# A change to a kernel

A Trainium2 kernel in raw Bass. Each change is traced through the code before it is run; then its result is given, and at the end why.

## The inputs

From the reference program:

~~~python
D_MODEL = 1024
BATCH = 1
SEQ = 512
DEPTH = 1
CHUNK = 64
QBLK = 128
A_QBLK = CHUNK
HEAD_DIM = 64
A_HEADS = 8
A_DIM = A_HEADS * HEAD_DIM
IDX_HEADS = 8
IDX_DIM = 64
TOPK_MAX = 256
B_HEADS = 8
B_DIM = B_HEADS * HEAD_DIM
C_HEADS = 4
C_HEAD_DIM = 128
C_DIM = C_HEADS * C_HEAD_DIM
N_MEM = 256
N_BRANCH = 3
D_FF = ((8 * D_MODEL // 3 + 255) // 256) * 256
REL_BUCKETS = 32
REL_MAX_DIST = 128
EPS = 1e-6
SPLIT_SIZES = (A_DIM, A_DIM, A_DIM, IDX_HEADS * IDX_DIM, IDX_DIM, IDX_HEADS,
               B_DIM, B_DIM, B_DIM, C_DIM, N_BRANCH * D_MODEL)
N_IN = sum(SPLIT_SIZES)
DEPTH_2 = 2
N_A = DEPTH_2 // 2
N_B = DEPTH_2 - N_A
PLE_DIM = 256
ROPE_THETA = 10000.0
A_HEADS_2 = 4
A_DQK = 128
A_DV = 256
A_QK = A_HEADS_2 * A_DQK
A_VW = A_HEADS_2 * A_DV
A_CONV = 4
A_CHUNK = 64
A_COLS = 2 * A_QK + 3 * A_VW + 2 * A_HEADS_2
B_KV_HEADS = 4
B_HD = 128
DILATED_GROUPS = ((128, 1), (512, 4), (2048, 16))
B_GROUPS = len(DILATED_GROUPS)
B_QW = B_GROUPS * B_KV_HEADS * B_HD
def setup_inputs(seed=0):
    out = dict(first_inputs(seed))
    for name, value in second_inputs(seed + 1).items():
        if name != "x":
            out[name + "_2"] = value
    return out
def setup_inputs(seed=0):
    import zlib
    import numpy as np
    out = dict(_drawn_inputs(seed))
    spreads = {}
    factors = {'b_gate': 8.0,
     'g_mem': 8.0,
     'g_mix_post': 3.319,
     'g_ffn_pre': 3.147,
     'g_ffn_post': 4.719,
     'hnorm_a_2': 3.598,
     'norm_kv_2': 8.0,
     'knorm_2': 8.0,
     'norm_b_2': 8.0,
     'qnorm_b_2': 8.0,
     'ple_norm_2': 7.307}
    for name, (base, spread) in spreads.items():
        noise = np.random.default_rng([zlib.crc32(name.encode()), seed]).standard_normal(out[name].shape)
        drawn = base * np.exp(spread * noise) if base else spread * noise
        out[name] = __import__('jax').numpy.asarray(drawn.astype(out[name].dtype))
    for name, factor in factors.items():
        out[name] = (out[name] * factor).astype(out[name].dtype)
    return out
~~~

## The kernel

This version passes the check below. Parts that the changes do not touch are left out, as marked.

~~~python
from contextlib import ExitStack
import math
import numpy as np
import concourse.bass as bass
from concourse import mybir
F32 = mybir.dt.float32
F32R = mybir.dt.float32r
ALU = mybir.AluOpType
ACT = mybir.ActivationFunctionType
AX_X = mybir.AxisListType.X
ds = bass.ds
P = 128
S = 512
NT = S // P
D = 1024
KD = D // P
SLAB = 2048
HALF = 512
# ... lines 19 to 29 left out
C_BQ, C_BV, C_CQ, C_GATE = 2120, 3144, 3656, 4168
STAGES = [("mk", 2), ("mv", 2), ("cq", 2), ("ik", 1), ("iq", 2), ("aqk", 4), ("av", 2), ("bqk", 4),
          ("bv", 2), ("gate", 24), ("wout", 4), ("ffn_in", NF), ("ffn_out", NF // 2),
# ... lines 33 to 39 stand in the diff
    g = a = v = 0
    for name, n in STAGES:
        BASE[name], EV_A[name], EV_V[name] = g, a, v
        da, dv = SHARES.get(name, (n, n))
# ... lines 44 to 54 left out
NORMS = {n: i for i, n in enumerate(["mem", "x", "post", "ffn", "fpost", "a2", "g0", "kv3", "g1"])}
# ... lines 56 to 60 left out
SEAMS = {"ffnA": "ffn_in", "a2A": "gt2"}
# ... lines 62 to 82 left out
def constants():
# ... lines 84 to 99 left out
    rope = np.stack([np.cos(ang), np.sin(ang)], 1).astype(np.float32)
# ... lines 101 to 106 left out
    return {"c_sq": sq.reshape(P, -1), "c_onehot": onehot, "c_rope": rope, "c_dil": dil}
# ... lines 108 to 112 left out
BESIDE_A = [("bqk", s, 8 * s, 8) for s in range(4)]
SCORE_STEPS = [6, 7, 8, 9, 10, 11, 14, 15, 16, 17, 18, 19]
IK_W = 72
def in_step(beside, step):
    return [(stage, s, b, k) for stage, s, first, steps in beside for b in range(2) for k in range(KD)
            if first + (KD * b + k) * steps // (2 * KD) == step]
def slabs_begun(beside, step):
# ... lines 120 to 125 stand in the diff
    return 2 if j < 6 else 0
def word_of(u):
# ... lines 128 to 130 left out
def over_slabs(eng, stage, body, first=0, count=None, unroll=2):
# ... lines 132 to 143 left out
def _program(nc, A, ctx):
    SB0 = 16512
    ARENA = 115
    def place(name, kib, words, dtype=F32, parts=P):
        return nc.alloc_sbuf_tensor_at(name, [parts, words], dtype, offset=SB0 + int(kib * 1024))
    def arena(name, kib, words, dtype=F32, parts=P):
        return place(name, ARENA + kib, words, dtype, parts)
    def sem(name):
        return ctx.enter_context(nc.semaphore(name))
# ... lines 153 to 161 left out
    rope = place("rope", 104.5, NT * 128)
    gain_row = place("gain_row", 108.5, D)
# ... lines 164 to 190 left out
    ROW = NT * D
# ... lines 192 to 200 left out
    mkT, mv = arena("mkT", 64, 4 * N_MEM), arena("mv", 68, 2 * HALF)
    iqT, ikT = arena("iqT", 16, 4 * S), arena("ikT", 24, S)
# ... lines 203 to 209 stand in the diff
    sp_raw, sp_hi, sp_lo = arena("sp_raw", 77, PACK), arena("sp_hi", 87, PACK, F32R), arena("sp_lo", 58, PACK, F32R)
    sums_r = place("sums_r", 103.5, 2 * P, F32R)
    aqk_hi, aqk_lo = arena("aqk_hi", 32, 8 * S, F32R), place("aqk_lo", 0, 8 * S, F32R)
# ... lines 213 to 220 left out
    probT = [place(f"probT{a}", 99.5 + 2 * a, S) for a in range(2)]
    early_logits, early_up = (place(n, 99.5 + 2 * a, S) for a, n in enumerate(("early_logits", "early_up")))
# ... lines 223 to 232 left out
    o2, z2 = arena("o2", 33, ROW), arena("z2", 49, ROW)
# ... lines 234 to 248 left out
    q3 = [arena(f"q3{g}", 48 + 8 * g, NT * HALF) for g in range(3)]
# ... lines 250 to 256 left out
    k3R = place("k3_residues", 101.5, 4 * S)
# ... lines 258 to 261 left out
    w_own, w_other, w_gap, w_factor = ([arena(f"{n}{x}", 90 + x + 0.125 * i, 32) for x in range(2)] for i, n in enumerate(("own", "other", "gap", "factor")))
    w_joint, w_part, w_share = ([arena(f"{n}{x}", 90.5 + x + 0.0625 * i, 16) for x in range(2)] for i, n in enumerate(("joint", "part", "share")))
    prob3T = [place(f"prob3T{a}", k, S) for a, k in enumerate((80, 82, 86))]
    prob_y = place("prob_y", 84, S)
    y3_hi, y3_lo = place("y3_hi", 64, 4 * S, F32R), place("y3_lo", 72, 4 * S, F32R)
    banks = ctx.enter_context(nc.psum_tensor("banks", [P, 8, 512], F32))
# ... lines 268 to 273 left out
    ld_vec, ld_const, ld_ident, ld_vec0 = sem("ld_vec"), sem("ld_const"), sem("ld_identity"), sem("ld_first_vec")
    first_rows, first_half_hi = sem("first_rows_loaded"), sem("first_halves_hi")
    root_diag_made, root_row, mk_scaled = sem("root_diagonal_made"), sem("root_row_made"), sem("mk_scaled")
# ... lines 277 to 282 stand in the diff
    ev_a, ev_v = sem("emptied_by_scalar"), sem("emptied_by_vector")
    raw_init = sem("raw_init")
    t_done, t_hi, t_lo = sem("transposed"), sem("transposed_hi"), sem("transposed_lo")
# ... lines 286 to 291 left out
    at_log, at_neg, at_exp, at_norm = sem("logits"), sem("logits_negated"), sem("exponents"), sem("probs")
# ... lines 293 to 298 left out
    st_z, st_ln, st_sp, st_r, st_a, st_am, st_pv, st_hi, st_lo = (sem(n) for n in (
        "stick_z", "stick_ln", "stick_sp", "stick_r", "stick_a", "stick_masked", "stick_pv", "stick_hi", "stick_lo"))
# ... lines 301 to 324 left out
    def wait_tile(eng, stage, t, c=0):
        if t < NT - 1:
            eng.wait_ge(tile_done, (NT - 1) * (GROUP_NO[stage] + c) + t + 1)
        else:
            eng.wait_ge(slab_used, BASE[stage] + COUNT[stage] // GROUPS[stage] * (c + 1))
# ... lines 330 to 342 left out
    def stat_at(buf, u, s):
        x, far_unit, h, i = unit_of(u)
        at_ = 4 * (4 * far_unit + i) + 2 * s + h % 2
        return buf[x][:, at_:at_ + 1]
    def share_at(h, far_unit, i):
        at_ = 2 * (4 * far_unit + i) + h % 2
# ... lines 349 to 357 left out
    def _(sp):
        first = slot_of(raw, 0).rearrange("p (k c) -> p k c", k=KD)
        def first_slab(k0, n, loaded):
            sp.dma_start(first[:, k0:k0 + n], A["w_mem_kv"][k0 * P:(k0 + n) * P, 0:256].rearrange("(k p) c -> p k c", p=P)).then_inc(loaded, 16)
        sp.dma_start(sq[:, 0:P], A["c_sq"][:, 0:P]).then_inc(ld_ident, 16)
        first_slab(0, 4, first_rows)
        for t in range(2):
            sp.dma_start(mem_rows[:, t * D:(t + 1) * D], A["mem"][t * P:(t + 1) * P, :]).then_inc(ld_mem[t], 16)
        first_slab(4, 2, slab_in[0])
        first_slab(6, 2, slab_in[0])
        def load(stage, pieces, first=0, count=None, unroll=2):
            def body(i, s, j):
                g, slot, _ = at(BASE[stage], i, s, unroll)
                if BASE[stage] + s >= 2:
                    sp.wait_ge(lo_made, g - 1)
                for dst, src in pieces(slot, s, j):
                    sp.dma_start(dst, src).then_inc(slab_in[slot], 16)
            over_slabs(sp, stage, body, first, count, unroll)
        def columns(w, c0, rows=D, width=256):
# ... lines 377 to 382 left out
        def load_wide(stage, w, order=(0, 1, 2)):
            per = COUNT[stage] // WIDE[stage]
            for s in range(COUNT[stage]):
# ... lines 386 to 388 left out
                sp.wait_ge(lo_made, g - 1)
                for q in (0, 2):
                    sp.dma_start(dst[:, q:q + 2], w[row + q * P:row + (q + 2) * P, HALF * c:HALF * (c + 1)].rearrange("(k p) c -> p k c", p=P)
# ... lines 392 to 401 left out
        for row, v in ((40, A["norm_b_2"]), (48, A["ple_norm_2"][0]), (56, A["ple_norm_2"][1]), (V_BGATE, A["b_gate"])):
            sp.dma_start(vec_rows[row:row + v.shape[0] // P, :], v.rearrange("(k p) -> k p", p=P)).then_inc(ld_vec, 16)
        for t in (0, 2):
            sp.dma_start(R3[:, t:t + 2], A["x"][t * P:(t + 2) * P, :].rearrange("(t p) d -> p t d", p=P)).then_inc(ld_x[t // 2], 16)
            if t == 0:
                load("mv", columns(A["w_mem_kv"], HALF), 0, 1)
        sp.dma_start(sq[:, P:], A["c_sq"][:, P:]).then_inc(ld_const, 16)
# ... lines 409 to 411 left out
        load("iq", columns(w_in, C_IQ))
        load("aqk", columns(w_in, C_AQ))
# ... lines 414 to 419 stand in the diff
                branch, col0 = s % 3, (2 * i + s // 3) * P
                up = A[("w_up_a", "w_up_b", "w_up_c")[branch]]
                sp.wait_ge(lo_made, g - 1)
                sp.dma_start(slot_of(raw, slot, KD * P).rearrange("p (k c) -> p k c", k=KD),
                             w_in[:, ds(C_GATE + branch * D + col0, P)].rearrange("(k p) c -> p k c", p=P)).then_inc(slab_in[slot], 16)
                sp.dma_start(slot_of(raw, slot, 12 * P)[:, KD * P:].rearrange("p (k c) -> p k c", k=4),
                             up[:, ds(col0, P)].rearrange("(k p) c -> p k c", p=P)).then_inc(slab_in[slot], 16)
        load("wout", full_rows(A["w_out"]))
# ... lines 428 to 431 left out
        load("ffn_out", full_rows(A["w_ffn_out"]))
# ... lines 433 to 436 left out
        load("gt2", gate_pieces)
        load("qk2", columns(A["w_in_a_2"], 0))
        load_wide("v2", A["w_in_a_2"][:, 1024:2048])
        load_wide("o2", A["w_in_a_2"][:, 2048:3072])
        load_wide("z2", A["w_in_a_2"][:, 3072:4096])
# ... lines 442 to 446 left out
        sp.wait_ge(ev_a, EV_A["kv3"] + 2)
        sp.wait_ge(ev_v, EV_V["kv3"] + 6)
        sp.dma_start(v_scratch.ap().rearrange("(t p) f -> p t f", p=P), v3[:].rearrange("p (t f) -> p t f", t=NT)).then_inc(v_out, 16)
        load("z3", columns(A["w_in_b_2"], 3 * HALF))
        sp.wait_ge(v_out, 16)
        sp.wait_ge(rp_T, 12)
        sp.dma_start(v3R[:], v_scratch.ap().rearrange("(j c) f -> j (c f)", c=4)).then_inc(v_in, 16)
        load_wide("wout3", A["w_out_b_2"])
        def statistics(x):
            sp.wait_ge(dl_exp, 16 * (x + 1))
            sp.dma_start(near_scratch[x].ap().rearrange("(t p) w -> p t w", p=P), w_own[x][:, 0:16].rearrange("p (t w) -> p t w", t=NT)).then_inc(st_out, 16)
            sp.dma_start(far_scratch[x].ap().rearrange("(j c) w -> j (c w)", c=4), w_own[x][:, 16:32]).then_inc(st_out, 16)
            sp.wait_ge(st_out, 32 * (x + 1))
            sp.dma_start(w_other[x][:, 0:16].rearrange("p (t w) -> p t w", t=NT), far_scratch[x].ap().rearrange("(t p) w -> p t w", p=P)).then_inc(st_in, 16)
            sp.dma_start(w_other[x][:, 16:32], near_scratch[x].ap().rearrange("(j c) w -> j (c w)", c=4)).then_inc(st_in, 16)
# ... lines 462 to 465 left out
        for c in range(2):
            for t in range(NT):
                sp.wait_ge(r_cols, 8 + 4 * c + t + 1)
                sp.dma_start(A["out"][t * P:(t + 1) * P, HALF * c:HALF * (c + 1)], R3[:, t, HALF * c:HALF * (c + 1)]).then_inc(out_done, 16)
        sp.wait_ge(out_done, 128)
    @block.gpsimd
    def _(pool):
        pool.memset(half_neg[:], -0.5).then_inc(raw_init, 1)
        def split_lo(g0, g1):
            def one(g, slot):
                pool.wait_ge(hi_made, g + 1)
                pool.tensor_tensor(slot_of(w_lo, slot), slot_of(raw, slot), slot_of(w_hi, slot).bitcast(F32),
                                   ALU.subtract).then_inc(lo_made, 1)
# ... lines 479 to 634 left out
    def _(pe):
        def mm(out, lhsT, rhs, start, stop, **kw):
            return pe.matmul(out, lhsT, rhs, start=start, stop=stop, **kw)
# ... lines 638 to 641 left out
        def transposes(name, rows, tiles, tok_tiles=NT, first=0, first_tile=0):
# ... lines 643 to 663 left out
        def wait_slab(stage, i, s, j, unroll=2, whole=True):
# ... lines 665 to 673 left out
        def transposed_ahead(name, rows, tok_tiles=NT, begun=False):
# ... lines 675 to 689 left out
        def in_quarters(stage, s, ready=None):
# ... lines 691 to 699 left out
        def gemm_T(stage, x_hi, x_lo, kt=KD, tok=S, first=0, count=None, after=None, whole=True):
# ... lines 701 to 712 left out
        def gemm_wide(stage, c, x_hi, x_lo, half, kt=KD, ready=None, bank_free=None, between=None, after_tile=None):
            per = kt // 4
            for s in range(per):
# ... lines 716 to 720 left out
                for t in range(NT):
                    if s == 0 and bank_free is not None:
                        bank_free(t)
                    for k in range(4 * s, 4 * s + 4):
                        if t == 0 and ready is not None:
                            ready(k)
                        at_ = slice(k * S + t * P, k * S + (t + 1) * P)
# ... lines 728 to 736 left out
        def gemm_rows(stage, x_hi, x_lo, kt=KD, tok=S, width=256, first=0, count=None, after=None, between=None, whole=True, begun=0):
            def body(i, s, j, ready=None):
# ... lines 739 to 741 left out
                tiles = tok // P
                order = [(t, k) for t in range(tiles) for k in range(kt)] if tok == S else [(t, k) for k in range(kt) for t in range(tiles)]
                for t, k in order[begun:]:
# ... lines 745 to 747 left out
                    at_ = slice(k * tok + t * P, k * tok + (t + 1) * P)
# ... lines 749 to 820 left out
        U_C, U_A, U_D = 0, 16, 48
        for step in range(16 + LAG_OUT):
# ... lines 823 to 846 left out
            for j, pair, t in score_pairs(step):
# ... lines 848 to 851 left out
                for b in range(2):
                    rows = slice(64 * b, 64 * b + 64)
                    mm(banks[:, score_bank(j) + b, 0:(t + 1) * P], iqT[rows, pair * S + t * P:pair * S + (t + 1) * P],
                       ikT[rows, 0:(t + 1) * P], True, True).then_inc(x_mm, 1)
# ... lines 856 to 861 left out
        def pair_logits(n):
            pe.wait_ge(at_neg, U_A + n)
            passes = ((aqk_hi, aqk_hi), (aqk_hi, aqk_lo), (aqk_lo, aqk_hi))
            for no, (queries, keys) in enumerate(passes):
                for m in (n, n + 1):
                    h, t = head_and_tile(m)
                    rows = slice(64 * (m % 2), 64 * (m % 2) + 64)
# ... lines 869 to 871 left out
                    if no == 2:
                        ins.then_inc(at_log, 1)
        def pair_outputs(n):
            pe.wait_ge(at_trc, U_A + n + 2)
            if n == 0:
                pe.wait_ge(ev_a, EV_A["bqk"])
                pe.wait_ge(ev_v, EV_V["bqk"])
# ... lines 879 to 893 left out
        for step in range(32 + LAG_OUT):
# ... lines 895 to 917 left out
        def gate_slab(i, s):
            slot = wait_slab("gate", i, s, s + 6 * i, 6)
            gate_logits(slot, 2 * slot, 0, KD)
            gate_up(slot, 2 * slot + 1, s, 0, 4).then_inc(slab_used, 1)
        EARLY = BASE["gate"] % 2
        def early_products(first, stop):
            for n in range(first, stop):
# ... lines 925 to 931 left out
                else:
# ... lines 933 to 935 left out
                    if n == KD + 3:
                        ins.then_inc(slab_used, 1)
# ... lines 938 to 947 stand in the diff
                off = (kt - jt) * P
                ins = mm(stick_tiles(h)[jt][:, off:], sums_r[:, 0:P] if jt == kt else sums_r[:, P:2 * P],
                         part[:, TILE_AT[kt]:TILE_AT[kt] + TILE_N[kt]], False, part is sp_lo and kt == NT - 1, skip_group_check=True)
            return ins
        def stick_pair(p):
# ... lines 953 to 955 left out
            for kt in range(NT):
                for b in range(2):
                    h = 2 * p + b
                    ins = mm(banks[64 * b:64 * b + 64, 0, kt * P:], bv[:, kt * HALF + h * 64:kt * HALF + (h + 1) * 64],
                             stick_a[h % 4][:, TILE_AT[kt]:TILE_AT[kt] + TILE_N[kt]], kt == 0, kt == NT - 1, skip_group_check=True)
# ... lines 961 to 971 left out
        for step in range(1, 8 + 2):
# ... lines 973 to 1008 left out
        gate_up(1 - EARLY, 0, 1, 0, 4).then_inc(slab_used, 1)
        pe.wait_ge(lo_made, BASE["gate"] + 3)
        gate_logits(EARLY, 2 * EARLY, 0, KD)
        gate_up(EARLY, 2 * EARLY + 1, 2, 0, 4).then_inc(slab_used, 1)
# ... lines 1013 to 1017 left out
        def gemm_whole(stage, x_hi, x_lo, ready=None, ahead_of_last=None):
# ... lines 1019 to 1024 left out
            for s, products in turns:
# ... lines 1026 to 1028 left out
                for q, t in products:
# ... lines 1030 to 1038 left out
                    at_ = slice(k * S + t * P, k * S + (t + 1) * P)
# ... lines 1040 to 1056 left out
        def by_halves(name, slabs):
            for half, t0 in (("A", 0), ("B", 2)):
# ... lines 1059 to 1062 left out
                for n, (bank, blocks, weights_of, made) in enumerate(slabs):
                    for b, k in [(b, k) for k0 in (0, 4) for b in range(blocks) for k in range(k0, k0 + 4)]:
# ... lines 1065 to 1070 left out
                        at_ = slice(k * S + c.start, k * S + c.stop)
# ... lines 1072 to 1121 left out
        gemm_wide("z2", 1, h_hi, h_lo, 1, after_tile={(0, 0): gate_columns, (1, 2): lambda: head_logits(0)})
        for step in range(1, 4 + 1):
# ... lines 1124 to 1151 left out
        def gated_addition(g_name, gate_stage, plain_stage, p_hi, p_lo, between=None):
            def rows_ahead(first, count):
                for k in range(first, first + count):
                    bank = transposed_bank(g_name, k)
# ... lines 1156 to 1178 left out
                  bank_free=lambda t: pe.wait_ge(t_lo, TR["kv3"] + t + 1), after_tile={(0, 2): columns_1})
        gemm_wide("kv3", 1, hk_hi, hk_lo, 1, between=normalised_0, after_tile={(1, 1): normalised_1})
        def rope_transposes(group):
            half = (group + 1) % 2
# ... lines 1183 to 1216 left out
        def pair_of_logits(pair):
            bank = logit_bank(pair)
# ... lines 1219 to 1257 left out
        def turned(group):
# ... lines 1259 to 1262 left out
            bank = 4 + group % 2
# ... lines 1264 to 1270 left out
        def head_outputs(group):
# ... lines 1272 to 1287 left out
            else:
                if h == 0:
                    pe.wait_ge(v_in, 16)
                rows = out.rearrange("p (j c) -> p j c", c=4)
# ... lines 1292 to 1297 left out
        def head_products(k, tiles):
            pe.wait_ge(lo_made, g + 1)
            pe.wait_ge(at_lo, 8 + k + 1)
            for t in tiles:
                at_ = slice(k * S + t * P, k * S + (t + 1) * P)
# ... lines 1303 to 1331 left out
    def _(act):
# ... lines 1333 to 1336 left out
        for rows, v in ((slice(V_CONV, V_CONV + 16), A["conv_a_2"][0:2]), (slice(V_CONV + 16, V_HEAD), A["conv_a_2"][2:4])):
# ... lines 1338 to 1344 left out
        def split_hi(i, stage, s, unroll=2):
            if BASE[stage] + s + 1 >= SLABS:
                return
            g, slot, turn = at(BASE[stage], i, s + 1, unroll)
            words = {BASE["ik"]: KD * IK_W, BASE["gt2"]: KD * P}.get(BASE[stage] + s + 1, SLAB)
            act.wait_ge(slab_in[slot], 32 * (turn + 1))
            if BASE[stage] + s + 1 >= 2:
                act.wait_ge(slab_used, g - 1)
            act.activation(slot_of(w_hi, slot, words), slot_of(raw, slot, words), ACT.Copy).then_inc(hi_made, 1)
        def each_slab(stage, empty, first=0, count=None, unroll=2, split_first=True):
# ... lines 1355 to 1366 left out
        def to_T(dst, tok=S, scale=1.0, shift=0):
            def empty(i, s, j, slot):
                act.activation(dst[:, ds((2 * j + shift) * tok, tok)], banks[:, 2 * slot, 0:tok], ACT.Copy, scale=scale).then_inc(ev_a, 1)
            return empty
        def to_rows(dst, width, tiles=NT):
            rows = dst[:].rearrange("p (t d) -> p t d", d=width)
# ... lines 1373 to 1380 left out
        def sigmoid_rows(dst):
            rows = dst[:].rearrange("p (t d) -> p t d", d=D)
# ... lines 1383 to 1388 left out
        def squares(norm, t, src):
            act.activation(junk[:], src, ACT.Square, scale=D ** -0.5, accum_out=sum_at(norm, t)).then_inc(n_sq, 1)
# ... lines 1391 to 1396 left out
        def split_group(stage, c, split_first=True):
# ... lines 1398 to 1401 left out
        def sigmoid_group(stage, c, half, dst):
            for t in range(NT):
                wait_tile(act, stage, t, c)
                act.activation(dst[:, t * D + 512 * c:t * D + 512 * c + 512], banks[:, 4 * half + t, :], ACT.Sigmoid).then_inc(ev_a, 1)
        def load_p(layer):
            act.dma_start((p_rows, p_rows2)[layer][:].rearrange("p (t d) -> p t d", t=NT), A["p_2"][layer].rearrange("(t p) d -> p t d", p=P)).then_inc(ld_p, 16)
        def half_hi(name, gain, first, tiles):
            c = slice(0, 256) if name[-1] == "A" else slice(256, 512)
            for k in range(first, tiles):
                act.wait_ge(t_done, TR[name] + k + 1)
                act.activation(h_hi[:, k * S + c.start:k * S + c.stop], banks[:, transposed_bank(name, k), c], ACT.Copy,
                               scale=col[:, gain + k:gain + k + 1]).then_inc(t_hi, 1)
        def transposed_hi(name, tiles, gain, dst, tok=S, first=0):
            for k in range(first, tiles):
                n = TR[name] + k
                act.wait_ge(t_done, n + 1)
                scale = 1.0 if gain is None else col[:, gain + k:gain + k + 1]
                act.activation(dst[:, k * tok:(k + 1) * tok], banks[:, transposed_bank(name, k), 0:tok], ACT.Copy, scale=scale).then_inc(t_hi, 1)
# ... lines 1420 to 1423 left out
        def copy_probs(u, dst, n, tr=None):
# ... lines 1425 to 1427 left out
            act.activation(dst[:, 0:n], banks[:, 6, 0:n], ACT.Copy).then_inc(at_trc, 1)
        U_C, U_A, U_D = 0, 16, 48
        def first_halves(stage, s):
            g = BASE[stage] + s
            at_ = (g % 2) * SLAB
            if g >= 2:
                act.wait_ge(slab_used, g - 1)
# ... lines 1435 to 1438 left out
            act.activation(w_hi[:, at_:at_ + SLAB // 2], raw[:, at_:at_ + SLAB // 2], ACT.Copy).then_inc(first_half_hi, 1)
            if g:
                act.activation(w_hi[:, at_ + SLAB // 2:at_ + SLAB], raw[:, at_ + SLAB // 2:at_ + SLAB], ACT.Copy).then_inc(hi_made, 1)
# ... lines 1442 to 1445 left out
        act.activation(w_hi[:, SLAB // 2:SLAB], raw[:, SLAB // 2:SLAB], ACT.Copy).then_inc(hi_made, 1)
# ... lines 1447 to 1457 left out
        act.wait_ge(slab_used, BASE["mk"] + 2)
        to_T(mkT, N_MEM)(0, 1, 1, (BASE["mk"] + 1) % 2)
# ... lines 1460 to 1463 left out
        act.wait_ge(slab_used, BASE["mv"] + 1)
# ... lines 1465 to 1467 left out
        split_hi(0, "mv", 1)
        act.wait_ge(col_made, 4)
        transposed_hi("x", 4, V_GAIN["x"], h_hi)
        transposed_hi("x", KD, V_GAIN["x"], h_hi, first=4)
        act.wait_ge(slab_used, BASE["mv"] + 2)
# ... lines 1473 to 1480 stand in the diff
            for stage, s in slabs_finished(slabs, step):
                act.wait_ge(slab_used, BASE[stage] + s + 1)
                empty[stage, s](0, s, s, (BASE[stage] + s) % 2)
            for stage, s in slabs_begun(slabs, step):
                split_hi(0, stage, s)
        def index_keys(i, s, j, slot):
            act.activation(ikT[0:64, :], banks[0:64, 2 * slot, :], ACT.Copy)
            act.activation(ikT[64:128, :], banks[0:64, 2 * slot, :], ACT.Copy).then_inc(ev_a, 1)
        def index_relus(step):
            for j, pair, t in score_pairs(step):
# ... lines 1491 to 1493 left out
                for b in range(2):
                    at_ = 2 * (j % 2) + b
                    act.activation(relu[:, at_ * S:at_ * S + (t + 1) * P], banks[:, score_bank(j) + b, 0:(t + 1) * P], ACT.Relu,
                                   scale=0.125).then_inc(x_relu, 1)
        def selected_hi(i, s, j, slot):
            for b in range(2):
                ins = act.activation(aqk_hi[:, ds((2 * j + b) * S, S)], banks[:, 2 * slot + b, :], ACT.Copy,
                                     scale=0.125 if s < 2 else 1.0)
            ins.then_inc(ev_a, 1)
        each_slab("ik", index_keys)
        empty_c = {("iq", 0): to_T(iqT), ("iq", 1): to_T(iqT), ("aqk", 0): selected_hi}
        for step in range(16 + LAG_OUT):
# ... lines 1506 to 1511 left out
            if (step - LAG_OUT) % 4 == 3 and step >= LAG_OUT:
                h = (step - LAG_OUT) // 4
                act.wait_ge(at_out, U_C + 4 * h + 4)
                act.activation(yc_hi[:, h * S:(h + 1) * S], banks[:, 7, :], ACT.Copy).then_inc(at_hi, 1)
            beside(BESIDE_C, step, empty_c)
        index_relus(15 + LAG_OUT)
        beside(BESIDE_C, 16 + LAG_OUT, empty_c)
        act.wait_ge(x_acc, 24)
        act.wait_ge(bias_out, 16)
        act.dma_start(bias[:].rearrange("p (h j) -> p h j", h=8), bass.AP(scratch, 1, [[1, P], [SPAN, 8], [1, S]])).then_inc(ld_bias, 16)
# ... lines 1522 to 1528 stand in the diff
                copy_probs(u, probT[u % 2], (head_and_tile(step - LAG_T)[1] + 1) * P)
            if step < 32:
                exponents(U_A + step, prob[(U_A + step) % 4], (head_and_tile(step)[1] + 1) * P)
            if (step - LAG_OUT) % 8 == 7 and step >= LAG_OUT:
# ... lines 1533 to 1539 stand in the diff
        def chained(ins):
            links[0] += 1
            ins.then_inc(chain_a, 1)
            return links[0]
        for step in range(8 + 2):
            if step < 8:
# ... lines 1546 to 1550 left out
                for n, c in enumerate((LATER, FIRST)):
                    act.wait_ge(st_z, 2 * step + n + 1)
                    made.append(chained(act.activation(e[:, c], z[:, c], ACT.Abs)))
                for n, c in enumerate((LATER, FIRST)):
                    act.wait_ge(chain_a, made[n])
                    made[n] = chained(act.activation(e[:, c], e[:, c], ACT.Exp, scale=-1.0))
            if step == 5:
                act.wait_ge(early_gate_done, 1)
                act.activation(early_logits[:], banks[:, 1, :], ACT.Copy).then_inc(early_out, 1)
            if step == 7:
                act.wait_ge(slab_used, BASE["gate"] + 1)
                act.activation(early_up[:], banks[:, 1, :], ACT.Copy).then_inc(early_out, 1)
            for n, c in enumerate((LATER, FIRST)):
# ... lines 1564 to 1568 left out
                    act.wait_ge(st_r, 2 * h + n + 1)
                    act.activation(stick_a[h % 4][:, c], flat[:, stick_at(h) + c.start:stick_at(h) + c.stop], ACT.Exp).then_inc(st_a, 1)
# ... lines 1571 to 1576 stand in the diff
                pair = (step - 3) // 2
                if pair == 3:
                    split_hi(0, "gate", 1, 6)
                act.wait_ge(st_pv, pair + 1)
# ... lines 1581 to 1587 stand in the diff
            act.wait_ge(ev_v, EV_V["gate"] + j - 1)
            ft = 2 * i + s // 3
            act.activation(gate[slot][:], banks[:, 2 * slot, :] if logits is None else logits, ACT.Sigmoid,
                           bias=col[:, ds(V_BGATE + KD * (s % 3) + ft, 1)]).then_inc(ev_a, 1)
        def gate_slab(i, s, split=True, logits=None):
            if split:
                split_hi(i, "gate", s, 6)
            g, slot, _ = at(BASE["gate"], i, s, 6)
            act.wait_ge(slab_used, g + 1)
            gate_of(i, s, s + 6 * i, slot, logits)
        act.wait_ge(early_out, 1)
        gate_slab(0, 0, False, early_logits[:])
        gate_slab(0, 1, False, banks[:, 1, :])
# ... lines 1601 to 1606 stand in the diff
        def scaled_rows(norm, first):
            act.wait_ge(n_rs, PRE_ROOTS[norm])
            for t in range(first, NT):
                m = NT * NORMS[norm] + t
                act.activation(xs[:, t * D:(t + 1) * D], R3[:, t], ACT.Copy, scale=rstd[:, m:m + 1]).then_inc(n_xs_act, 1)
        def projection_squares(stage, post, pre, name, split_first, split_second):
            def projected(t):
                wait_tile(act, stage, t)
                act.activation(junk[:], flat[:, 1024 * t:1024 * t + 1024], ACT.Square, scale=D ** -0.5,
                               accum_out=sum_at(post, t)).then_inc(n_sq, 1)
                act.wait_ge(n_sq, squares_no(post, t, False))
            def updated(t):
                act.wait_ge(r_tile, NT * (stage == "ffn_out") + t + 1)
                act.activation(junk[:], R3[:, t], ACT.Square, scale=D ** -0.5, accum_out=sum_at(pre, t)).then_inc(n_sq, 1)
# ... lines 1621 to 1639 left out
        act.dma_start(gain_row[:], A["g_ffn_post"].partition_broadcast(P)).then_inc(ld_gain, 16)
# ... lines 1641 to 1644 left out
        for s in range(2):
            act.wait_ge(slab_used, BASE["ffn_in"] + s + 1)
# ... lines 1647 to 1652 left out
        act.wait_ge(ev_v, EV_V["gt2"])
        act.dma_start(gain_row[:, 0:P], A["knorm_2"].partition_broadcast(P)).then_inc(ld_gain, 16)
        act.dma_start(gain_row[:, P:2 * P], A["qnorm_b_2"].partition_broadcast(P)).then_inc(ld_gain, 16)
# ... lines 1656 to 1660 left out
        act.wait_ge(slab_used, BASE["qk2"])
# ... lines 1662 to 1673 left out
        for c in range(2):
            split_group("v2", c, c > 0)
            for t in (0, 2):
                wait_tile(act, "v2", t, c)
                act.activation(rows_v[:, t, 2 * c:2 * c + 2, 0:256], banks[:, 4 * (1 - c) + t, :].rearrange("p (h c) -> p h c", h=2),
                               ACT.Copy).then_inc(ev_a, 1)
# ... lines 1680 to 1685 left out
        for h in range(4):
            act.dma_start(m_all[h][:], row_scratch.ap()[h].partition_broadcast(P)).then_inc(row_in, 16)
# ... lines 1688 to 1702 left out
        act.wait_ge(slab_used, BASE["wout2"])
        load_p(0)
        for step in range(4 + 2):
# ... lines 1706 to 1760 left out
        def rope_squares(group):
            stage, c = ("kv3", 0) if group == 0 else ("q3", group - 1)
            half = 0 if group == 0 else (group + 1) % 2
            for t in range(NT):
                wait_tile(act, stage, t, c)
                m = NT * NORMS["kv3"] + t
                act.activation(rope_sq[:, t * HALF:(t + 1) * HALF], banks[:, 4 * half + t, :], ACT.Square,
                               scale=rstd[:, m:m + 1] if group == 0 else 1.0).then_inc(rp_sq, 1)
# ... lines 1769 to 1777 left out
        def rope_copies(group):
            half = (group + 1) % 2
# ... lines 1780 to 1815 left out
            wait_tile(act, "kv3", t, 1)
# ... lines 1817 to 1858 left out
    def _(dve):
# ... lines 1860 to 1864 left out
        def each_slab(stage, empty, first=0, count=None):
# ... lines 1866 to 1870 left out
        def to_T(dst, tok=S, scale=1.0):
            def empty(i, s, j, slot):
                dve.tensor_scalar(dst[:, ds((2 * j + 1) * tok, tok)], banks[:, 2 * slot + 1, 0:tok], scale, None, ALU.mult).then_inc(ev_v, 1)
            return empty
        def to_rows(dst, width, tiles=NT):
            rows = dst[:].rearrange("p (t d) -> p t d", d=width)
# ... lines 1877 to 1891 left out
        def mean_squares(norm, tiles=NT, first=0):
# ... lines 1893 to 1906 left out
        def scaled_rows(norm, root_no, src, dst, tiles=NT):
# ... lines 1908 to 1910 left out
        def half_lo(name, gain, first, tiles):
            c = slice(0, 256) if name[-1] == "A" else slice(256, 512)
            for k in range(first, tiles):
                at_ = slice(k * S + c.start, k * S + c.stop)
# ... lines 1915 to 1917 left out
        def transposed_lo(name, tiles, gain, hi, lo, tok=S, first=0):
            for k in range(first, tiles):
                n = TR[name] + k
                dve.wait_ge(t_hi, n + 1)
                scale = 1.0 if gain is None else col[:, gain + k:gain + k + 1]
# ... lines 1923 to 1932 left out
        U_C, U_A, U_D = 0, 16, 48
# ... lines 1934 to 1961 left out
        def beside(slabs, step, empty):
            for stage, s in slabs_finished(slabs, step):
                dve.wait_ge(slab_used, BASE[stage] + s + 1)
                empty[stage, s](0, s, s, (BASE[stage] + s) % 2)
# ... lines 1966 to 1969 left out
        def index_sums(step):
            for j, pair, t in score_pairs(step):
                for b in range(2):
                    h, at_ = 2 * pair + b, 2 * (j % 2) + b
# ... lines 1974 to 1990 left out
        for step in range(16 + LAG_OUT):
            index_sums(step - 2)
            if step < 16:
                u = U_C + step
                dve.wait_ge(at_log, u + 1)
# ... lines 1996 to 2008 left out
        for step in (14, 15):
# ... lines 2010 to 2020 left out
        def select(n):
            rnd, phase, t = n // 6, n // 3 % 2, 1 + n % 3
            c = slice(ROW_AT[t], ROW_AT[t] + (t + 1) * P)
# ... lines 2024 to 2033 left out
        for n, (stage, s, empty) in enumerate(to_empty):
# ... lines 2035 to 2037 left out
            if n_now == n_select:
                dve.wait_ge(selected, n_select)
                for t in range(1, NT):
                    ins = dve.tensor_scalar(score_row(t), work[:, ROW_AT[t]:ROW_AT[t] + (t + 1) * P], TAKEN, NEG, ALU.not_equal, ALU.mult)
# ... lines 2042 to 2048 stand in the diff
                n = (t + 1) * P
                dve.wait_ge(at_log, u + 1)
                dve.wait_ge(at_tr, u - 3)
                dve.wait_ge(offset_made, step + 1)
                dve.tensor_tensor_reduce(out=prob[u % 4][:, 0:n], in0=banks[:, 4 + u % 2, 0:n], in1=offset[step % 2][:, 0:n], scale=-1.0,
                                         scalar=3.0e38, op0=ALU.add, op1=ALU.min,
                                         accum_out=negmax[:, word_of(u):word_of(u) + 1]).then_inc(at_neg, 1)
            if 1 <= step <= 32:
                normalise(U_A + step - 1, prob[(U_A + step - 1) % 4], (head_and_tile(step - 1)[1] + 1) * P)
# ... lines 2058 to 2064 stand in the diff
            for n, c in enumerate((LATER, FIRST)) if step < 8 else ():
                at_z = stick_at(step)
                dve.wait_ge(st_ln, 2 * step + n + 1)
# ... lines 2068 to 2083 left out
                dve.tensor_tensor(sp_lo[:, c], sp_raw[:, c], sp_hi[:, c].bitcast(F32), ALU.subtract).then_inc(st_sl, 1)
            if step == 0:
                dve.wait_ge(slab_used, BASE["bv"] + 2)
                to_rows(bv, HALF)(0, 1, 1, (BASE["bv"] + 1) % 2)
            if step >= 3 and step % 2 == 1:
                pair = (step - 3) // 2
                dve.wait_ge(st_hi, pair + 1)
                dve.tensor_tensor(yb_lo[:, pair * S:(pair + 1) * S], banks[:, 0, :], yb_hi[:, pair * S:(pair + 1) * S].bitcast(F32),
                                  ALU.subtract).then_inc(st_lo, 1)
        def gated(i, s, up=None):
# ... lines 2094 to 2102 left out
            if branch == 2:
# ... lines 2104 to 2106 left out
                dve.tensor_tensor(lo, summed[:], hi.bitcast(F32), ALU.subtract).then_inc(lo_merged, 1)
# ... lines 2108 to 2116 left out
        def projection(stage, post, pre, gains_loaded, tiles_before, name):
            dve.wait_ge(ld_gain, gains_loaded)
# ... lines 2119 to 2123 left out
            def pre_mean(t, tiles=1):
                dve.wait_ge(n_sq, squares_no(post, t + tiles - 1, True))
# ... lines 2126 to 2187 left out
        for s in range(COUNT["qk2"]):
            slot = (BASE["qk2"] + s) % 2
            dve.wait_ge(slab_used, BASE["qk2"] + s + 1)
            for b in range(2):
                f, bank, acc = 2 * s + b, banks[:, 2 * slot + b, :], conv[b]
# ... lines 2193 to 2239 left out
        for step in range(4 + 2):
# ... lines 2241 to 2300 left out
        def rope_tables(gain):
# ... lines 2302 to 2304 left out
            for half in range(2):
                cos, sin = cos_sin[:, :, 0, :], cos_sin[:, :, 1, :]
                own, other = (gains[:, s, :].unsqueeze(1).broadcast_to([P, NT, 64]) for s in (half, 1 - half))
# ... lines 2308 to 2311 left out
        def rope_rows(group):
            dst = k3 if group == 0 else q3[group - 1]
            half = 0 if group == 0 else (group + 1) % 2
            for t in range(NT):
                bank, turned = banks[:, 4 * half + t, :], rope_u[t % 2]
# ... lines 2317 to 2337 left out
            wait_tile(dve, "kv3", t, 1)
            dve.tensor_scalar(v3[:, t * HALF:(t + 1) * HALF], banks[:, 4 + t, :], root_of("kv3", t), None, ALU.mult).then_inc(ev_v, 1)
# ... lines 2340 to 2466 left out
~~~

## The check

Each version is built for the chip and then run in the instruction-level simulator with its race detector on. The run must end, and the outputs must be finite and agree with the reference within bounds. A version can fail by a data race, a semaphore race, a deadlock, NaN or inf, wrong values, a read of memory that it has not written, or a refusal by the build. The simulator fills memory that was never written with NaN and refuses most reads of bytes that still belong to an earlier tile.

## Change 1, to the kernel above

~~~diff
--- before.py
+++ after.py
@@ -33,7 +33,7 @@
           ("gt2", 1), ("qk2", 4), ("v2", 4), ("o2", 4), ("z2", 4), ("wout2", 4), ("pp0", 1), ("pg0", 4),
           ("kv3", 4), ("q3", 6), ("z3", 2), ("wout3", 2), ("pp1", 1), ("pg1", 4)]
 WHOLE = ("wout", "ffn_out", "pp0", "pp1")
-SHARES = {"wout": (0, 1), "ffn_out": (0, 1), "pp0": (4, 4), "pp1": (4, 4), "gt2": (0, 1), "o2": (8, 0), "z2": (8, 8), "kv3": (2, 6), "q3": (0, 12), "pg0": (8, 0),
+SHARES = {"bqk": (0, 4), "wout": (0, 1), "ffn_out": (0, 1), "pp0": (4, 4), "pp1": (4, 4), "gt2": (0, 1), "o2": (8, 0), "z2": (8, 8), "kv3": (2, 6), "q3": (0, 12), "pg0": (8, 0),
           "pg1": (8, 0), "wout2": (0, 8), "wout3": (0, 8)}
 BASE, EV_A, EV_V, COUNT = {}, {}, {}, dict(STAGES)
 def _number_stages():
@@ -120,6 +120,10 @@
     return [p[:2] for p in in_step(beside, step - 1) if p[2:] == (0, 0)]
 def slabs_finished(beside, step):
     return [p[:2] for p in in_step(beside, step - 1) if p[2:] == (1, KD - 1)]
+def query_block(h):
+    return h // 2 + 4 * (h % 2)
+def stick_parts(step):
+    return [(n // 2, n % 2) for n in range(8) if 8 * (n // 2 + 1) + n % 2 == step]
 def score_pairs(step):
     return [(j, j // 3, 1 + j % 3) for j, at_step in enumerate(SCORE_STEPS) if at_step == step]
 def score_bank(j):
@@ -203,7 +207,11 @@
     relu = arena("relu", 74, 4 * S)
     iw_row = arena("iw_row", 26, S, parts=8)
     masks, work = arena("masks", 48, PACK), arena("work", 53, PACK)
-    bqkT = arena("bqkT", 16, 8 * S)
+    q_stack = arena("q_stack", 16, 8 * S, F32R)
+    k_twice_hi = [[place(f"k_twice_hi{x}{b}", k, S, F32R) for b, k in enumerate(at_)] for x, at_ in enumerate(((0, 2), (4, 12)))]
+    k_twice_lo = [[place(f"k_twice_lo{x}{b}", k, S, F32R) for b, k in enumerate(at_)] for x, at_ in enumerate(((8, 10), (104.5, 106.5)))]
+    k_late_hi = [place(f"k_late_hi{x}", k, S, F32R) for x, k in enumerate((6, 14))]
+    k_late_lo = [place(f"k_late_lo{x}", k, S, F32R) for x, k in enumerate((108.5, 110.5))]
     yb_hi, yb_lo = arena("yb_hi", 16, 4 * S, F32R), arena("yb_lo", 24, 4 * S, F32R)
     bv = arena("bv", 64, NT * HALF)
     stick_a = [arena(f"stick_a{n}", k, PACK) for n, k in enumerate((72, 82, 48, 53))]
@@ -277,6 +285,7 @@
     ld_x, ld_mem = [sem("ld_x0"), sem("ld_x1")], [sem("ld_mem0"), sem("ld_mem1")]
     ld_onehot, bias_out, ld_bias, ld_gain, ld_p = (sem(n) for n in ("ld_onehot", "bias_out", "ld_bias", "ld_gain", "ld_p"))
     ld_gates, ld_late, x_again = sem("ld_gates"), sem("ld_late"), sem("x_loaded_again")
+    stick_hi_made, k_twice = sem("stick_hi_made"), [sem(f"keys_twice{n}") for n in range(3)]
     row_out, row_in = sem("stabiliser_row_out"), sem("stabiliser_rows_in")
     slab_in = [sem("slab_in0"), sem("slab_in1")]
     hi_made, lo_made, slab_used = sem("hi_made"), sem("lo_made"), sem("slab_used")
@@ -414,6 +423,12 @@
         load("av", columns(w_in, C_AV))
         load("bqk", columns(w_in, C_BQ))
         load("bv", columns(w_in, C_BV))
+        sp.wait_ge(stick_hi_made, 6)
+        sp.wait_ge(ev_v, EV_V["bqk"] + 3)
+        for x in range(2):
+            for tiles in (k_twice_hi[x], k_twice_lo[x]):
+                sp.dma_start(tiles[0][64:128, :].bitcast(F32), tiles[0][0:64, :].bitcast(F32)).then_inc(k_twice[0], 16)
+                sp.dma_start(tiles[1][0:64, :].bitcast(F32), tiles[1][64:128, :].bitcast(F32)).then_inc(k_twice[0], 16)
         with sp.Fori(0, KD // 2) as i:
             for s in range(6):
                 g, slot, _ = at(BASE["gate"], i, s, 6)
@@ -938,10 +953,13 @@
         def stick_tiles(h):
             return [flat[:, stick_at(h) + TILE_AT[kt]:stick_at(h) + TILE_AT[kt] + TILE_N[kt]] for kt in range(NT)]
         def stick_z_mm(h, tiles):
-            rows = slice(64 * (h % 2), 64 * (h % 2) + 64)
+            x, b = h // 2 % 2, h % 2
+            if h in (0, 4, 6):
+                pe.wait_ge(k_twice[h // 2 - 1 if h else 0], 128)
             for kt in tiles:
-                ins = mm(stick_tiles(h)[kt], bqkT[rows, (4 + h // 2) * S + kt * P:(4 + h // 2) * S + (kt + 1) * P],
-                         bqkT[rows, (h // 2) * S + kt * P:(h // 2 + 1) * S], kt != 3, False, skip_group_check=True)
+                queries = q_stack[:, query_block(h) * S + kt * P:(query_block(h) + 1) * S]
+                mm(stick_tiles(h)[kt], k_twice_hi[x][b][:, kt * P:(kt + 1) * P], queries, kt != 3, False, skip_group_check=True)
+                ins = mm(stick_tiles(h)[kt], k_twice_lo[x][b][:, kt * P:(kt + 1) * P], queries, False, False, skip_group_check=True)
             ins.then_inc(st_z, 1)
         def stick_sums(h, part, pairs):
             for jt, kt in pairs:
@@ -1473,8 +1491,6 @@
         to_rows(mv, HALF, 2)(0, 1, 1, (BASE["mv"] + 1) % 2, root_mem)
         split_hi(0, "cq", 0)
         each_slab("cq", to_T(cqT), split_first=False)
-        act.dma_start(rope[:].rearrange("p (t c) -> p t c", t=NT), A["c_rope"].rearrange("(t p) b c -> p t (b c)", p=P)).then_inc(ld_late, 16)
-        act.dma_start(gain_row[:], A["g_mix_post"].partition_broadcast(P)).then_inc(ld_gain, 16)
         for b in range(2):
             act.dma_start(gate_bias[0:4, b:b + 1], A["b_gate_a_2"][4 * b:4 * b + 4].rearrange("(h o) -> h o", o=1)).then_inc(ld_gates, 16)
         def beside(slabs, step, empty):
@@ -1522,7 +1538,22 @@
         each_slab("aqk", selected_hi, 1, 1)
         each_slab("aqk", selected_hi, 2, 2)
         each_slab("av", to_rows(av, HALF))
-        empty_a = {("bqk", s): to_T(bqkT, scale=0.125 if s < 2 else 1.0) for s in range(4)}
+        def stick_hi(s, b):
+            bank = banks[:, 2 * ((BASE["bqk"] + s) % 2) + b, :]
+            if b == 0:
+                act.wait_ge(slab_used, BASE["bqk"] + s + 1)
+            if s < 2:
+                for half in range(2):
+                    n = query_block(4 * s + 2 * b + half)
+                    ins = act.activation(q_stack[64 * half:64 * half + 64, n * S:(n + 1) * S], bank[64 * half:64 * half + 64], ACT.Copy, scale=0.125)
+            elif s == 2:
+                act.wait_ge(at_log, U_A + 24)
+                act.activation(k_twice_hi[b][0][0:64, :], bank[0:64], ACT.Copy)
+                ins = act.activation(k_twice_hi[b][1][64:128, :], bank[64:128], ACT.Copy)
+            else:
+                act.wait_ge(at_log, U_A + 32)
+                ins = act.activation(k_late_hi[b][:], bank, ACT.Copy)
+            ins.then_inc(stick_hi_made, 1)
         for step in range(32 + LAG_OUT):
             if 0 <= step - LAG_T < 32:
                 u = U_A + step - LAG_T
@@ -1533,7 +1564,10 @@
                 pair = (step - LAG_OUT) // 8
                 act.wait_ge(at_out, U_A + 8 * pair + 8)
                 act.activation(ya_hi[:, pair * S:(pair + 1) * S], banks[:, 7, :], ACT.Copy).then_inc(at_hi, 1)
-            beside(BESIDE_A, step, empty_a)
+            for s, b in stick_parts(step):
+                stick_hi(s, b)
+            for stage, s in slabs_begun(BESIDE_A, step):
+                split_hi(0, stage, s)
         each_slab("bv", to_rows(bv, HALF), 0, 1)
         split_hi(0, "bv", 1)
         act.preload_act_table_set("natural_log_exp_and_others")
@@ -1571,6 +1605,12 @@
             if step == 0:
                 act.wait_ge(slab_used, BASE["bv"] + 2)
                 to_rows(bv, HALF)(0, 1, 1, (BASE["bv"] + 1) % 2)
+            if step in (1, 3):
+                x = step // 2
+                for twice, late in ((k_twice_hi[x], k_late_hi[x]), (k_twice_lo[x], k_late_lo[x])):
+                    for b in range(2):
+                        for half in range(2):
+                            act.dma_start(twice[b][64 * half:64 * half + 64, :].bitcast(F32), late[64 * b:64 * b + 64, :].bitcast(F32)).then_inc(k_twice[1 + x], 16)
             if step == 2:
                 split_hi(0, "gate", 0, 6)
             if step >= 3 and step % 2 == 1:
@@ -1581,7 +1621,7 @@
                 act.activation(yb_hi[:, pair * S:(pair + 1) * S], banks[:, 0, :], ACT.Copy).then_inc(st_hi, 1)
         act.wait_ge(st_r, 16)
         act.preload_act_table_set("sigmoid_and_others")
-        act.wait_ge(at_log, 48)
+        act.wait_ge(st_z, 16)
         def rows_again(t):
             act.dma_start(R3[:, t], A["x"][t * P:(t + 1) * P, :]).then_inc(x_again, 16)
         def gate_of(i, s, j, slot, logits=None):
@@ -1601,6 +1641,8 @@
         for s in range(2, 6):
             gate_slab(0, s)
             rows_again(s - 2)
+        act.dma_start(gain_row[:], A["g_mix_post"].partition_broadcast(P)).then_inc(ld_gain, 16)
+        act.dma_start(rope[:].rearrange("p (t c) -> p t c", t=NT), A["c_rope"].rearrange("(t p) b c -> p t (b c)", p=P)).then_inc(ld_late, 16)
         with act.Fori(1, KD // 2) as i:
             for s in range(6):
                 gate_slab(i, s)
@@ -2042,7 +2084,25 @@
                 ins.then_inc(mask_made, 1)
             dve.wait_ge(slab_used, BASE[stage] + s + 1)
             empty(0, s, s, (BASE[stage] + s) % 2)
-        empty_a = {("bqk", s): to_T(bqkT, scale=0.125 if s < 2 else 1.0) for s in range(4)}
+        def stick_low(s, b):
+            bank = banks[:, 2 * ((BASE["bqk"] + s) % 2) + b, :]
+            dve.wait_ge(stick_hi_made, 2 * s + b + 1)
+            if s == 2:
+                dve.wait_ge(at_log, U_A + 24)
+            for half in range(2) if s < 3 else ():
+                own, other = slice(64 * half, 64 * half + 64), slice(64 - 64 * half, 128 - 64 * half)
+                if s < 2:
+                    n = query_block(4 * s + 2 * b + half)
+                    c = slice(n * S, (n + 1) * S)
+                    out, high = q_stack[other, c], q_stack[own, c]
+                else:
+                    out, high = k_twice_lo[b][half][own, :], k_twice_hi[b][half][own, :]
+                ins = dve.scalar_tensor_tensor(out=out, in0=bank[own], scalar=0.125 if s < 2 else 1.0, in1=high.bitcast(F32),
+                                               op0=ALU.mult, op1=ALU.subtract)
+            if s == 3:
+                ins = dve.tensor_tensor(k_late_lo[b][:], bank, k_late_hi[b][:].bitcast(F32), ALU.subtract)
+            if b == 1:
+                ins.then_inc(ev_v, 1)
         for step in range(32 + LAG_OUT):
             if step < 32:
                 u, t = U_A + step, head_and_tile(step)[1]
@@ -2058,7 +2118,8 @@
             if (step - LAG_OUT) % 8 == 7 and step >= LAG_OUT:
                 pair = (step - LAG_OUT) // 8
                 output_lo(5 + pair, banks[:, 7, :], ya_hi, ya_lo, pair)
-            beside(BESIDE_A, step, empty_a)
+            for s, b in stick_parts(step - 1):
+                stick_low(s, b)
         each_slab("bv", to_rows(bv, HALF), 0, 1)
         dve.tensor_copy(sums_r[:], sq[:, SQ["ntri"] * P:(SQ["ntri"] + 2) * P]).then_inc(sums_made, 1)
         for step in range(8 + 2):
~~~

### Trace

1. Hunks in order.
   - `SHARES`: "bqk" goes from (4, 4) to (0, 4), so `EV_A` and `EV_V` change for later stages.
   - New helpers `query_block` and `stick_parts`.
   - `bqkT` is replaced by `q_stack` (arena 16, 16 KiB), `k_twice_hi`, `k_twice_lo`, `k_late_hi` and `k_late_lo`.
   - New semaphores `stick_hi_made` and `k_twice[0..2]`.
   - SP: two waits and eight SBUF copies before the gate loads.
   - PE: `stick_z_mm` has two F32R products per tile.
   - ScalarE: the `rope` and `gain_row` loads move; `stick_hi` replaces `to_T`; sixteen copies at steps 1 and 3; the wait on `at_log` 48 becomes one on `st_z` 16.
   - VectorE: `stick_low` replaces `to_T`.

2. Space and overlays. `aqk_lo` is at KiB 0 to 16, in 2 KiB blocks: queries 0..3, keys 4..7. `k_twice_hi` takes KiB 0, 2, 4, 12 (blocks 0, 1, 2, 6), `k_twice_lo[0]` takes 8, 10 (blocks 4, 5), and `k_late_hi` takes 6, 14 (blocks 3, 7). Are these blocks still being read? Eight units make a pair of heads. `act.wait_ge(at_log, U_A + 24)` covers pairs 0..2, hence blocks 0-2 and 4-6. `act.wait_ge(at_log, U_A + 32)` covers blocks 3 and 7 before `k_late_hi`. VectorE repeats the 24 wait before the low key parts. Each block matches its wait.

3. The upper addresses. `k_twice_lo[1]` is at 104.5 and 106.5, `k_late_lo` at 108.5 and 110.5. `rope` is 512 words, 104.5 to 106.5; `gain_row` is 4 KiB, 108.5 to 112.5; `sums_r` ends at 104.5. Both loads have moved later, so nothing pending writes there. The use of 106.5 to 108.5 at this time is in left-out lines, and no printed tile lives there then: `k3R` (101.5 to 109.5) is much later.

4. Schedule. `BESIDE_A` finishes slab s at 8s + 7, so `slabs_finished` gave 8, 16, 24, 32. `stick_parts` gives 8, 9, 16, 17, 24, 25, 32, 33; VectorE runs one step later, up to 34. Does the loop reach 34? It runs to 31 + `LAG_OUT`. `SCORE_STEPS` contains 19 and the PE loop `range(16 + LAG_OUT)` issues those scores, while `act.wait_ge(x_acc, 24)` needs all twelve pairs; so 15 + `LAG_OUT` is at least 19. `LAG_OUT` is at least 4, and step 34 is inside. `split_hi` keeps its steps through `slabs_begun`: 1, 9, 17, 25.

5. Query contents. Slab s, block b holds heads 4s + 2b and the next. For s = 0 the blocks are 0, 4, 1, 5; for s = 1 they are 2, 6, 3, 7. ScalarE writes the rounded part on the head's own 64 rows with scale 0.125; VectorE writes `0.125 * bank - high` on the other 64 rows: half 0 to 64:128, half 1 to 0:64. All 128 rows of each block are written. The VectorE inputs are one PSUM and one SBUF operand at the same start, so there is neither a second PSUM input nor two SBUF inputs.

6. Early writes. Blocks 4 and 5 (arena 24 to 28) are now written at s = 0, formerly at s = 2; they cover `ikT` and `iw_row`. `act.wait_ge(x_acc, 24)` precedes this loop, so score products reading `ikT` are over. The last reader of `iw_row` is left out; its place in the index scoring puts it before `x_acc` 24, though that is not printed.

7. Key contents. For s = 2, b = x: `k_twice_hi[x][0][0:64]` gets head 2x and `k_twice_hi[x][1][64:128]` head 2x + 1. SP copies each to its other half. That is 2 × 2 × 2 = 8 copies, 128 increments, matching `pe.wait_ge(k_twice[...], 128)`. SP first waits `stick_hi_made` 6 (s = 2, b = 1) and `EV_V["bqk"] + 3` (three slabs), so both sources exist. For s = 3, `k_late` b holds heads 4 + 2b and 5 + 2b; the ScalarE copies put rows 64b of `late` x into both halves of `twice[b]`, again 8 copies per step. `stick_z_mm` uses x = h // 2 % 2: head 4 has x = 0 and `k_twice[1]`; head 6 has x = 1 and `k_twice[2]`. Only the full count of each semaphore is waited on.

8. Copies over live keys. At step 1 ScalarE has waited `st_z` 3 and 4, so both parts of heads 0 and 1 are done; PE matmuls complete in order, as the Trainium skill's tensor engine page states, and `st_z` is on the last product. At step 3, `st_z` 8 frees x = 1. Is `k_late` complete for a DMA from ScalarE's own queue? VectorE waits `stick_hi_made` 8, then raises `ev_v` to `EV_V["bqk"] + 4`. Before step 1 ScalarE waits `slab_used` for `bv` + 2, and that second `bv` slab reuses the banks of `bqk` slab 3. The PE wait for that emptying is in left-out `wait_slab`, and it must be on `ev_v` to protect banks VectorE reads. Given that, both writes are ordered before the copies.

9. Could the PE block on head 4 while ScalarE needs the PE at step 1? A head takes 1280 words, 2.5 banks, so few heads are ahead at once. ScalarE at step 1 waits only for heads 0 and 1 and an earlier `st_r`. Head 4's product lies after those. No cycle appears.

10. The changed share. `ev_v` is incremented once per slab, at b == 1: four, as declared; `ev_a` gets none. Does a PE wait for slab 2 demand `ev_a` from slab 0? The deciding lines of `wait_slab` are left out. A form `EV_A[stage] + j - 1`, as the gate's `act.wait_ge(ev_v, EV_V["gate"] + j - 1)` suggests, would ask for one increment that `bqk` no longer gives and would stop the PE. Other stages with zero shares are printed with special routines (`gemm_wide`, `gemm_whole`), or have one slab (`gt2`). This remains open; no printed line shows that wait.

11. PSUM banks. VectorE reads a bank only after `stick_hi_made` 2s + b + 1, by which time ScalarE has finished that bank; b = 0 and b = 1 are different banks. The PE reuse through `ev_v` implies the ScalarE read too. No collision.

12. Products. Keys [128, 128] against queries [128, 512 - 128kt], all F32R. The row sum gives key_hi × (q_hi + q_lo), then key_lo × the same: the full product. The start flag `kt != 3` is unchanged on the first product, and the second accumulates, with bits set by the first.

13. Later overlays. `yb_hi` pair p lies on `q_stack` block p and `yb_lo` pair p on block 4 + p, exactly heads 2p and 2p + 1; their z products precede `st_pv` p + 1. `act.wait_ge(st_z, 16)` comes before `rows_again`, `gain_row` and `rope`: all z products are finished, and they waited on `k_twice[2]`, so the copies out of `k_late` are finished too. PE order makes it imply `at_log` 48. `g_mix_post` remains the first `gain_row` load after the move.

14. Weighing. The riskiest new access is the ScalarE copy over `k_twice` at step 1, closed by the `st_z` waits. The one open matter is the PE's emptied-bank wait with a zero ScalarE share, which would be a deadlock on every schedule if written against `ev_a`; a hidden tenant of 106.5 KiB is second. No printed line fails, so the forecast is a pass with a reserve for the deadlock.

Verdict before the run: it passes the check (chance of passing: 70 in 100).

### Result

The version passed the check.

## Why change 1 passed

A near version failed with a data race:

~~~text
RaceCondition: Single-core race (core 0)
WRITE(yb_lo_110) without proper synchronization with prior op READ(q_stack_96) which is PE instruction #1716, but this WRITE is only synchronized with PE instructions through #1711.
Prior Instruction I-3389 :  PE Matmult out=[dt.float32@banks_set+1536:[[4096, 128], [1, 384]]] in=[dt.float32r@q_stack_96_set+2176:[[4096, 128], [1, 384]], dt.float32r@k_twice_lo00_101_set+128:[[512, 128], [1, 128]]] start_tensor_calc=False stop_tensor_calc=False tile_size=(128, 128) tile_position=(0, 0) 
[cut]
~~~

From that version to this one:

~~~diff
--- before.py
+++ after.py
@@ -121,4 +121,6 @@
 def slabs_finished(beside, step):
     return [p[:2] for p in in_step(beside, step - 1) if p[2:] == (1, KD - 1)]
+def query_block(h):
+    return h // 2 + 4 * (h % 2)
 def stick_parts(step):
     return [(n // 2, n % 2) for n in range(8) if 8 * (n // 2 + 1) + n % 2 == step]
@@ -956,5 +958,5 @@
                 pe.wait_ge(k_twice[h // 2 - 1 if h else 0], 128)
             for kt in tiles:
-                queries = q_stack[:, h * S + kt * P:(h + 1) * S]
+                queries = q_stack[:, query_block(h) * S + kt * P:(query_block(h) + 1) * S]
                 mm(stick_tiles(h)[kt], k_twice_hi[x][b][:, kt * P:(kt + 1) * P], queries, kt != 3, False, skip_group_check=True)
                 ins = mm(stick_tiles(h)[kt], k_twice_lo[x][b][:, kt * P:(kt + 1) * P], queries, False, False, skip_group_check=True)
@@ -1542,6 +1544,7 @@
                 act.wait_ge(slab_used, BASE["bqk"] + s + 1)
             if s < 2:
-                act.activation(q_stack[0:64, (4 * s + 2 * b) * S:(4 * s + 2 * b + 1) * S], bank[0:64], ACT.Copy, scale=0.125)
-                ins = act.activation(q_stack[64:128, (4 * s + 2 * b + 1) * S:(4 * s + 2 * b + 2) * S], bank[64:128], ACT.Copy, scale=0.125)
+                for half in range(2):
+                    n = query_block(4 * s + 2 * b + half)
+                    ins = act.activation(q_stack[64 * half:64 * half + 64, n * S:(n + 1) * S], bank[64 * half:64 * half + 64], ACT.Copy, scale=0.125)
             elif s == 2:
                 act.wait_ge(at_log, U_A + 24)
@@ -2090,5 +2093,6 @@
                 own, other = slice(64 * half, 64 * half + 64), slice(64 - 64 * half, 128 - 64 * half)
                 if s < 2:
-                    c = slice((4 * s + 2 * b + half) * S, (4 * s + 2 * b + half + 1) * S)
+                    n = query_block(4 * s + 2 * b + half)
+                    c = slice(n * S, (n + 1) * S)
                     out, high = q_stack[other, c], q_stack[own, c]
                 else:
~~~

The easiest place to break is the reuse of `q_stack` by the outputs. `yb_hi` and `yb_lo` lie on it, so pair p writes block p and block 4 + p. `query_block` returns `h // 2 + 4 * (h % 2)`, so those blocks hold heads 2p and 2p + 1. ScalarE waits `st_pv` at pair + 1 and VectorE waits `st_hi` at pair + 1. The outputs of a pair depend on both its heads' z products, so the overwritten queries are already used.

The near version indexed by `h`. Its block 4 held head 4, and `yb_lo` pair 0, written at step 3, fell on it. The message names this pair: a write of `yb_lo_110` against a PE read at `q_stack_96_set+2176`, which is 4 × 512 + 128, block 4 and tile 1. Its stationary operand is `k_twice_lo00`, used by heads 0 and 4, so block 4 makes it head 4. The write was ordered through PE #1711 and the read is #1716.

The deciding rule is the message's: a write by one engine must be synchronised with another engine's earlier reads of the same bytes. The four changed places (helper, PE read, ScalarE write, VectorE write) move the heads consistently. The pass settles nothing about the chip.

The trace in hindsight. The forecast was right. Step 13 decided it: "exactly heads 2p and 2p + 1". Step 14 ranked the `k_twice` copies as riskiest, but the near run failed on the query overlay.

Step 1 is false in "`EV_A` and `EV_V` change for later stages": the vector share stays 4, so only `EV_A` changes, by 4. Step 10 is false in "Other stages with zero shares are printed with special routines": the printed `gemm_wide` calls are for `z2` (8, 8) and `kv3` (2, 6), neither zero, and none is printed for `o2`, `q3` or `pg0`.

Steps 3, 6, 8 and 10 rested on left-out lines. The pass settles, in the simulator, the `ev_a` deadlock doubt, the tenant of 106.5 KiB and the `iw_row` reader.

To carry over. When a stacked operand shares bytes with outputs written pair by pair, work out which head each output block overwrites and check that the wait before the write covers that head's last read.
